# A change to a kernel

A Trainium2 kernel in raw Bass. Each change is traced through the code before it is run; then its result is given, and at the end why.

## The inputs

From the reference program:

~~~python
D_MODEL = 1024
BATCH = 1
SEQ = 128
DEPTH = 1
DEC_BATCH = 1
DEC_SEQ = 512
PAST_LEN = 256
GRID_W = 64
D_ATTN = D_MODEL // 2
HEAD_DIM = 64
N_HEADS_A = D_ATTN // HEAD_DIM
WIN_ROWS = 8
WIN_COLS = 16
D_POOL = D_MODEL // 4
POOL_WINDOWS = (2, 4, 8, 16)
POOL_GROUP_DIM = D_POOL // len(POOL_WINDOWS)
D_CONV = D_MODEL // 4
CONV_WIDTH = 31
D_MIX = D_ATTN + D_POOL + D_CONV
D_IN = 3 * D_ATTN + D_POOL + 2 * D_CONV
N_EXPERTS = 16
N_GROUPS = 4
EXPERTS_PER_GROUP = N_EXPERTS // N_GROUPS
TOP_K = 2
D_FF = 512
EPS = 1e-6
kernel_name = "hybrid_natten_pool_conformer_moe_diffusion_step"
_drawn_inputs = setup_inputs
def setup_inputs(seed: int = 0) -> dict:
    key = jax.random.key(seed)
    ks = jax.random.split(key, 32)
    def nrm(k, shape, s):
        return jax.random.normal(k, shape, jnp.float32) * s
    return {
        "x_prompt": nrm(ks[0], (BATCH, SEQ, D_MODEL), 1.0),
        "x_sample": nrm(ks[1], (DEC_BATCH, DEC_SEQ, D_MODEL), 1.0),
        "cache_k": nrm(ks[2], (DEC_BATCH, DEPTH, PAST_LEN, N_HEADS_A, HEAD_DIM), 1.0),
        "cache_v": nrm(ks[3], (DEC_BATCH, DEPTH, PAST_LEN, N_HEADS_A, HEAD_DIM), 1.0),
        "c": nrm(ks[4], (DEC_BATCH, D_MODEL), 1.0),
        "c_ctx": nrm(ks[5], (D_MODEL,), 1.0),
        "w_ada": nrm(ks[6], (DEPTH, D_MODEL, 6 * D_MODEL), 0.5 * D_MODEL ** -0.5),
        "b_ada": nrm(ks[7], (DEPTH, 6 * D_MODEL), 0.02),
        "norm1_g": 1.0 + nrm(ks[8], (DEPTH, D_MODEL), 0.1),
        "norm2_g": 1.0 + nrm(ks[9], (DEPTH, D_MODEL), 0.1),
        "w_in": nrm(ks[10], (DEPTH, D_MODEL, D_IN), D_MODEL ** -0.5),
        "w_out": nrm(ks[11], (DEPTH, D_MIX, D_MODEL), D_MIX ** -0.5),
        "rpb": nrm(ks[12], (DEPTH, N_HEADS_A, 2 * WIN_ROWS - 1, 2 * WIN_COLS - 1), 0.1),
        "pool_w": nrm(ks[13], (DEPTH, len(POOL_WINDOWS), POOL_GROUP_DIM, POOL_GROUP_DIM), POOL_GROUP_DIM ** -0.5),
        "pool_scale": 1.0 + nrm(ks[14], (DEPTH, D_POOL), 0.1),
        "conv_w": nrm(ks[15], (DEPTH, CONV_WIDTH, D_CONV), CONV_WIDTH ** -0.5),
        "conv_b": nrm(ks[16], (DEPTH, D_CONV), 0.02),
        "conv_ln_g": 1.0 + nrm(ks[17], (DEPTH, D_CONV), 0.1),
        "conv_ln_b": nrm(ks[18], (DEPTH, D_CONV), 0.02),
        "conv_pw_w": nrm(ks[19], (DEPTH, D_CONV, D_CONV), D_CONV ** -0.5),
        "conv_pw_b": nrm(ks[20], (DEPTH, D_CONV), 0.02),
        "w_router": nrm(ks[21], (D_MODEL, N_EXPERTS), D_MODEL ** -0.5),
        "b_router": nrm(ks[22], (N_EXPERTS,), 0.01),
        "moe_w_gate": nrm(ks[23], (DEPTH, N_EXPERTS, D_MODEL, D_FF), D_MODEL ** -0.5),
        "moe_w_up": nrm(ks[24], (DEPTH, N_EXPERTS, D_MODEL, D_FF), D_MODEL ** -0.5),
        "moe_w_down": nrm(ks[25], (DEPTH, N_EXPERTS, D_FF, D_MODEL), D_FF ** -0.5),
        "final_g": 1.0 + nrm(ks[26], (D_MODEL,), 0.1),
    }
def setup_inputs(seed=0):
    import zlib
    import numpy as np
    out = dict(_drawn_inputs(seed))
    spreads = {}
    factors = {'cache_k': 3.01,
     'rpb': 8.0,
     'pool_scale': 2.688,
     'conv_b': 6.061,
     'conv_ln_g': 2.879,
     'conv_ln_b': 6.258,
     'conv_pw_b': 8.0}
    for name, (base, spread) in spreads.items():
        noise = np.random.default_rng([zlib.crc32(name.encode()), seed]).standard_normal(out[name].shape)
        drawn = base * np.exp(spread * noise) if base else spread * noise
        out[name] = __import__('jax').numpy.asarray(drawn.astype(out[name].dtype))
    for name, factor in factors.items():
        out[name] = (out[name] * factor).astype(out[name].dtype)
    return out
~~~

## The kernel

This version passes the check below. Parts that the changes do not touch are left out, as marked.

~~~python
from contextlib import ExitStack
import numpy as np
import concourse.bass as bass
from concourse import mybir
from concourse.alu_op_type import AluOpType as ALU
ACT = mybir.ActivationFunctionType
F32 = mybir.dt.float32
U32 = mybir.dt.uint32
I32 = mybir.dt.int32
AX = mybir.AxisListType
P = 128
D = 1024
# ... lines 13 to 23 left out
NE, NG, EPG = 16, 4, 4
# ... lines 25 to 173 left out
def build(nc, t):
# ... lines 175 to 179 left out
    bank = [ctx.enter_context(nc.psum_tensor(f"bank{i}", [P, 512], F32)) for i in range(8)]
# ... lines 181 to 210 left out
    bc = ra[:, 0:4096].rearrange("p (b n) -> p b n", b=4)
# ... lines 212 to 233 left out
    before = rb[:, 13568 + 10 * NT:13568 + 10 * NT + (TT + 1) * NE]
# ... lines 235 to 255 left out
    fy = slots[:, :, :].rearrange("p a b -> p (a b)")[:, 0:2 * TT * D].rearrange("p (c k n) -> p c k n", c=TT, k=2)
# ... lines 257 to 264 left out
    S = {n: sem(n) for n in """cst_in rest_in w3_in vec_in cw_in small_in poolw_in cachek_in cachev_in rpb_in rpad_out rwin_out raw_in bc_in bc2_in
# ... lines 266 to 269 left out
        xt_full xt_evac_a xt_evac_d gu_full silu_done hid_done hidT_full hidT_evac_a hidT_evac_d y_full y_evac_a y_evac_d bcend_in
        sel_ready sel_full sel_evac_a sel_evac_d diag_ready sum_ready x2_ready ssq3_ready ms3_ready sqrt3_ready rms3_ready out_ready out_done
# ... lines 272 to 282 left out
        def link(ins):
            n[0] += 1
            ins.then_inc(S[name], 1)
            eng.wait_ge(S[name], n[0])
# ... lines 287 to 333 left out
    def _(sp):
# ... lines 335 to 392 left out
        def store(b, tile):
            sp.wait_ge(S["y_evac_a"], tile + 1)
            sp.wait_ge(S["y_evac_d"], tile + 1)
# ... lines 396 to 418 left out
            sp.wait_ge(S["gu_full"], tile * 2 + 1)
            load(b, 0, e)
            sp.wait_ge(S["gu_full"], tile * 2 + 2)
# ... lines 422 to 429 left out
            sp.wait_ge(S["gu_full"], tile * 2 + 1)
            load(b, 0, e)
            sp.wait_ge(S["gu_full"], tile * 2 + 2)
# ... lines 433 to 457 left out
        for c in range(TT):
            sp.wait_ge(S["out_ready"], c + 1)
            if c < 4:
                sp.dma_start(t["y_sample"][0, c * P:(c + 1) * P], fy[:, c, 1, :]).then_inc(S["out_done"], 16)
            else:
                sp.dma_start(t["y_prompt"][0], fy[:, c, 1, :]).then_inc(S["out_done"], 16)
        sp.wait_ge(S["out_done"], 16 * TT)
    @block.scalar
    def _(act):
        link = chained(act, "act_chain")
# ... lines 468 to 638 left out
        def h2_out_of_psum(i):
            for hf in range(2):
                b = filled(act, "hT", i, hf)
                evac(h2T[:, 4 * hf:4 * hf + 4, i * P:(i + 1) * P], b[:, :].rearrange("p (k n) -> p k n", k=4))
# ... lines 643 to 666 left out
        def tiles(i, b):
# ... lines 668 to 689 left out
            if turn(i, b) == NE - 1:
                sc.activation(ylast[:, 0:512], bank[4][:, :], ACT.Copy).then_inc(S["y_evac_a"], 1)
                act.wait_ge(S["y_full"], 2 * NE)
                sc.activation(ylast[:, 512:D], bank[5][:, :], ACT.Copy).then_inc(S["y_evac_d"], 1)
            else:
                sc.activation(yo[:, b, 0:w], bank[4][:, 0:w], ACT.Copy).then_inc(S["y_evac_a"], 1)
# ... lines 696 to 703 left out
        for d in range(TT):
            act.wait_ge(S["x2_ready"], d + 1)
            sc.activation(fy[:, d, 1, :], x[:, d, :], ACT.Square, accum_out=ss[:, 0, d:d + 1]).then_inc(S["ssq3_ready"], 1)
# ... lines 707 to 709 left out
    def _(dve):
        link = chained(dve, "dve_chain")
# ... lines 712 to 797 left out
            emptied(dve, "S", 8 * tile + 7)
# ... lines 799 to 822 left out
        def add_mixed(i, hf):
            if (i, hf) == (0, 0):
                dve.wait_ge(S["bc_in"], 16 * 4)
            b = filled(dve, "wo", i, hf)
            cols = slice(512 * hf, 512 * hf + 512)
            link(v.tensor_tensor(b[:, :], b[:, :], bc[:, 0 if i < 4 else 1, cols], ALU.mult))
            v.tensor_tensor(x[:, i, cols], x[:, i, cols], b[:, :], ALU.add).then_inc(S["evac_d"], 1)
# ... lines 830 to 845 left out
        for i in range(TT):
# ... lines 847 to 863 left out
            ins = v.scalar_tensor_tensor(h2[:, i % 2, :], x[:, i, :], ss[:, 2, i:i + 1],
                                         bc[:, 2, :] if i < 4 else bc2[:, 0, :], ALU.mult, ALU.mult)
# ... lines 866 to 1017 left out
        link(v.tensor_tensor(pairs, pairs, K("iota")[:, 2:NE].unsqueeze(1).to_broadcast([P, 14, 14]), ALU.mult))
        link(v.tensor_reduce(names[:, 1 + MAXOV:], pairs, AX.X, ALU.add))
        v.tensor_copy(oi[:, 0:1 + MAXOV + 14], names).then_inc(S["oi_ready"], 1)
        pf = ra[:, 4096:4160].rearrange("p (b n) -> p b n", b=2)
        for k in range(2):
            link(v.tensor_tensor(tmp, aff, hot[:, k], ALU.mult))
            link(v.tensor_reduce(wts[:, k, :], three(tmp), AX.X, ALU.add))
        link(v.tensor_tensor(pf[:, 1, 0:TT], wts[:, 0, :], wts[:, 1, :], ALU.add))
        link(v.reciprocal(pf[:, 1, 8:8 + TT], pf[:, 1, 0:TT]))
        for k in range(2):
            link(v.tensor_tensor(wts[:, k, :], wts[:, k, :], pf[:, 1, 8:8 + TT], ALU.mult))
        for b in range(2):
            dve.wait_ge(h2_out[b], 16 * (3 - b))
        v.tensor_tensor(diag, ident.unsqueeze(1).unsqueeze(1).to_broadcast([P, 2, TT, P]),
                        wts[:, :, :].unsqueeze(3).to_broadcast([P, 2, TT, P]), ALU.mult).then_inc(S["diag_ready"], 1)
        b = filled(dve, "table")
        evac(ridx[:, 2:NT], b[:, 2:NT])
        def xt_out(i, b):
            c = cap(turn(i, b))
            dve.wait_ge(S["xt_full"], i * 4 + (2 * b + 2))
            ge(dve, "gu_full", i * 4 + (2 * b - 2))
            v.tensor_copy(xt[:, b, 4:8, 0:c],
                          bank[1][:, :].rearrange("p (k n) -> p k n", k=4)[:, :, 0:c]).then_inc(S["xt_evac_d"], 1)
        def selection():
            mine = ov
            link(v.tensor_scalar(mine, til, float(VISIT[-1]), None, ALU.is_equal))
            link(v.tensor_tensor(mine, mine, wts[:, :, :], ALU.mult))
            hots = rowhot.rearrange("p (k i) n -> p k i n", k=2)
            link(v.tensor_tensor(hots, hots, mine.unsqueeze(3).to_broadcast([P, 2, TT, P]), ALU.mult))
            v.tensor_tensor(hots[:, 0], hots[:, 0], hots[:, 1], ALU.add).then_inc(S["sel_ready"], 1)
        def tiles(i, b):
            c = cap(turn(i, b))
            dve.wait_ge(S["silu_done"], i * 2 + (b + 1))
            dve.wait_ge(S["gu_full"], i * 4 + (2 * b + 2))
            ge(dve, "hidT_full", i * 4 + (2 * b - 2))
            for cols in {P: (slice(0, 256), slice(256, 512)), 96: (slice(0, 256), slice(256, 384)),
                         64: (slice(0, 128), slice(128, 256))}[c]:
                v.tensor_tensor(hid[:, b, cols], gs[:, b, cols], bank[3][:, cols], ALU.mult).then_inc(S["hid_done"], 1)
            if turn(i, b) == WTILE:
                dve.wait_ge(S["more_silu"], 1)
                v.tensor_tensor(hid2, gs2, bank[1][:, 0:P], ALU.mult).then_inc(S["more_hid"], 1)
            if turn(i, b) == 1:
                dve.wait_ge(S["sel_full"], 1)
                v.tensor_copy(picked[:, 512:NTOK], bank[5][:, 0:P]).then_inc(S["sel_evac_d"], 1)
            dve.wait_ge(S["hidT_full"], i * 4 + (2 * b + 2))
            ge(dve, "y_full", i * 4 + (2 * b - 2))
            a, w = {P: (256, 256), 96: (256, 128), 64: (128, 128)}[c]
            v.tensor_copy(hidT[:, b, a:a + w], bank[7][:, 0:w]).then_inc(S["hidT_evac_d"], 1)
            if turn(i, b) == WTILE:
                v.tensor_copy(hidT2, bank[7][:, 256:384]).then_inc(S["more_hidT_evac"], 1)
            xt_out(i + b, 1 - b)
            if turn(i, b) == 0:
                selection()
            if turn(i, b) == NE - 1:
                return
            dve.wait_ge(S["y_full"], i * 4 + (2 * b + 2))
            ge(dve, y_out[b], y_stored(i, b))
            a, w = (256, 256) if c == 64 else (512, 256 if c == 96 else 512)
            v.tensor_copy(yo[:, b, a:a + w], bank[5][:, 0:w]).then_inc(S["y_evac_d"], 1)
        over_tiles(dve, tiles)
        def mean_square(c):
            dve.wait_ge(S["ssq3_ready"], c + 1)
            v.tensor_scalar(ss[:, 0, c:c + 1], ss[:, 0, c:c + 1], 1.0 / D, EPS, ALU.mult, ALU.add).then_inc(S["ms3_ready"], 1)
        def inverse(c):
            dve.wait_ge(S["sqrt3_ready"], c + 1)
            v.reciprocal(ss[:, 2, c:c + 1], ss[:, 1, c:c + 1]).then_inc(S["rms3_ready"], 1)
        def finished(c):
            dve.wait_ge(S["rms3_ready"], c + 1)
            v.scalar_tensor_tensor(fy[:, c, 1, :], x[:, c, :], ss[:, 2, c:c + 1], bc[:, 2, :],
                                   ALU.mult, ALU.mult).then_inc(S["out_ready"], 1)
        dve.wait_ge(S["bcend_in"], 16 * 3)
        for c in range(FIRST):
            dve.wait_ge(fy_in[c], 32)
            link(v.tensor_scalar(fy[:, c, 1, :], fy[:, c, 1, :], wts[:, 1, c:c + 1], None, ALU.mult))
            link(v.scalar_tensor_tensor(fy[:, c, 0, :], fy[:, c, 0, :], wts[:, 0, c:c + 1], fy[:, c, 1, :], ALU.mult, ALU.add))
            link(v.tensor_tensor(fy[:, c, 0, :], fy[:, c, 0, :], bc[:, 0, :], ALU.mult))
            link(v.tensor_tensor(x[:, c, :], x[:, c, :], fy[:, c, 0, :], ALU.add))
        for c in range(TT):
            if c >= 1:
                mean_square(c - 1)
# ... lines 1098 to 1104 stand in the diff
            if c >= 1:
                finished(c - 1)
        mean_square(TT - 1)
        inverse(TT - 1)
        finished(TT - 1)
    @block.gpsimd
    def _(pool):
        link = chained(pool, "pool_chain")
        g = nc.gpsimd
        g.memset(cond[:, :, :], 0.0).then_inc(S["cond_zero"], 1)
        link(g.memset(rprow[0:120, :], 0.0))
        pool.dma_start(rprow[0:120, 0:31], t["rpb"][0].rearrange("h a b -> (h a) b")).then_inc(S["rpb_in"], 16)
        pool.dma_start(cwrow[0:2 * TAPS, :], t["conv_w"][0].rearrange("k (m p) -> (k m) p", p=P)).then_inc(S["cw_in"], 16)
        for name, rows in VR2:
            src = t[name]
            if len(src.shape) == 2:
                src = src[0]
            o = VO[name][0]
            pool.dma_start(cwrow[o:o + rows, :], src.rearrange("(a p) -> a p", p=P)).then_inc(S["cw_in"], 16)
        g.memset(poolw[:, :, :], 0.0).then_inc(S["rpad_ready"], 1)
        g.memset(vp[:, :, DH:DH + 1], 1.0).then_inc(S["ones_ready"], 1)
        g.memset(rc[:, 0:2 * LP], 0.0).then_inc(S["pads_ready"], 1)
        g.memset(cuts[11], 0.0).then_inc(S["zeros_ready"], 1)
        pool.wait_ge(S["rpad_ready"], 1)
        for q in range(4):
            a, m = 64 * (q % 2), q // 2
            pool.dma_start(poolw[a:a + 64, m, a:a + 64], t["pool_w"][0, q]).then_inc(S["poolw_in"], 16)
        pool.wait_ge(S["rpb_in"], 16)
        pool.dma_start(t["rpad"], rprow[0:120, :]).then_inc(S["rpad_out"], 16)
        filled(pool, "xT", TT - 1, 1)
        g.memset(re[:, 0:e0], 0.0).then_inc(S["pads_ready"], 1)
        def modulation(vec, a=0, n=KD):
            emptied(pool, "adT", 2 * vec + (a + n) // 4 - 1)
            m = mod[:, vec, :, a:a + n]
            def both(rows):
                return rows.unsqueeze(1).to_broadcast([P, 2, n])
            ins = g.tensor_tensor(m, m, both(V("b_ada")[:, 8 * vec + a:8 * vec + a + n]), ALU.add)
            if vec in (1, 4):
                link(ins)
                link(g.tensor_scalar(m, m, 1.0, None, ALU.add))
                ins = g.tensor_tensor(m, m, both(V("norm1_g" if vec == 1 else "norm2_g")[:, a:a + n]), ALU.mult)
            ins.then_inc(S["mod_ready"], 1)
        pool.wait_ge(S["evac_d"], 1)
        for a in (0, 4):
            modulation(0, a, 4)
            modulation(1, a, 4)
        pool.wait_ge(S["h_ready"], KD)
        g.tensor_copy(hT0[:, :, 0:64], hT[:, :, NLAT - 64:NLAT])
        g.tensor_copy(hT0[:, :, 64:128], hT[:, :, 0:64]).then_inc(S["h0_ready"], 1)
        pool.wait_ge(S["rpad_out"], 16)
        rp = t["rpad"].rearrange("(h a) w -> h a w", h=H)
        flat = t["rwin"].rearrange("q h a w -> (q h a w)")
        pool.wait_ge(S["zeros_ready"], 1)
        pool.dma_start(flat[0:8].unsqueeze(0), cuts[11][0:1, 0:8]).then_inc(S["rwin_out"], 16)
        pool.dma_start(flat[8 + 16384:24576].rearrange("(a b) -> a b", a=8), cuts[11][0:8, 0:1023]).then_inc(S["rwin_out"], 16)
        for qr in range(ROWS):
            pool.dma_start(flat[8 + 2048 * qr:8 + 2048 * qr + 2048].rearrange("(h a w) -> h a w", h=H, a=8),
                           rp[:, 7 - qr:15 - qr, 0:32]).then_inc(S["rwin_out"], 16)
        pool.wait_ge(S["rwin_out"], 16 * (ROWS + 2))
        for gq in range(2):
            for qc in range(GC):
                a = 15 - 8 * gq - qc
                pool.dma_start(cuts[8][64 * gq + 8 * qc:64 * gq + 8 * qc + 8, :],
                               flat[a:a + 16384].rearrange("(q n) -> q n", q=ROWS)).then_inc(S["raw_in"], 16)
        emptied(pool, "pac")
        seg = ((PADP, 0, NLAT), (CTXP + PADP, NLAT, NCTX))
        def mean(src, m, half):
            p = slice(64 * half, 64 * half + 64)
            for a, b, w in seg:
                link(g.tensor_scalar(df[p, m, b:b + w], src[p, m, a:a + w], K("invw")[p, m:m + 1], None, ALU.mult))
        pool.wait_ge(S["rest_in"], 16)
        link(g.tensor_tensor(s1[:, :, 1:LP], up[:, :, 0:LP - 1], up[:, :, 1:LP], ALU.add))
        mean(s1, 0, 0)
        link(g.tensor_tensor(s2[:, :, 2:LP - 1], s1[:, :, 1:LP - 2], s1[:, :, 3:LP], ALU.add))
        mean(s2, 0, 1)
        link(g.tensor_tensor(s1[:, :, 4:LP - 3], s2[:, :, 2:LP - 5], s2[:, :, 6:LP - 1], ALU.add))
        mean(s1, 1, 0)
        link(g.tensor_tensor(s2[:, :, 8:LP - 7], s1[:, :, 4:LP - 11], s1[:, :, 12:LP - 3], ALU.add))
        mean(s2, 1, 1)
        edge = K("edge").rearrange("p (m s n) -> p m s n", m=2, s=2)
# ... lines 1185 to 1215 left out
        for q, (vec, who) in enumerate(((0, 1), (0, 0), (2, 1), (1, 1))):
            pool.dma_start(bc[:, q, :], row(vec, who)).then_inc(S["bc_in"], 16)
# ... lines 1218 to 1220 left out
        for i in range(TT):
            if i < TT - 1:
                pool.wait_ge(S["hn_ready"], i + 1)
                g.tensor_tensor(h2[:, i % 2, :], h2[:, i % 2, :], bc[:, 3, :], ALU.add).then_inc(S["h2_ready"], 1)
# ... lines 1225 to 1228 left out
        for q, src in enumerate((row(3, 1), row(3, 0), t["final_g"].rearrange("(a n) -> a n", a=1).to_broadcast([P, D]))):
            pool.dma_start(bc[:, q, :], src).then_inc(S["bcend_in"], 16)
# ... lines 1231 to 1260 left out
        for c in range(TT):
            for k in range(2):
                g.indirect_dma_start(fy[:, c, k, :], None, t["yd"],
# ... lines 1264 to 1266 left out
    def _(pe):
# ... lines 1268 to 1304 left out
        for i in range(TT):
            pe.wait_ge(S["xn_ready"], i + 1)
            for hf in range(2):
                transposes(("xT", i, hf), [xn[:, i % 2, (4 * hf + q) * P:(4 * hf + q + 1) * P] for q in range(4)])
# ... lines 1309 to 1424 left out
        def project_out(i, hf):
            if not wo:
                wo.extend(slot("out", j).rearrange("p (k n) -> p k n", k=4) for j in range(2))
            b = take("wo", i, hf)
            for k in (4, 5, 6, 7, 0, 1, 2, 3):
                if (i, hf, k) == (0, 0, 0):
                    pe.wait_ge(S["mixed_ready"], 4)
                if (i, hf, k) == (4, 0, 0):
                    emptied(pe, "aT", 4)
                ins = mm(b[:, :], mT[:, k, i * P:(i + 1) * P], wo[k // 4][:, k % 4, 512 * hf:512 * hf + 512],
# ... lines 1435 to 1514 left out
        for i in range(1, TT + LAG):
# ... lines 1516 to 1518 left out
            if c >= 0:
# ... lines 1520 to 1523 left out
                for hf in range(2):
                    transposes(("hT", c, hf), [h2[:, c % 2, (4 * hf + q) * P:(4 * hf + q + 1) * P] for q in range(4)])
# ... lines 1526 to 1560 left out
        def xT(i, b, hf):
            if hf == 0:
# ... lines 1563 to 1566 left out
            for q in range(4):
                ins = nc.tensor.transpose(bank[hf][:, q * P:q * P + c], xg[0:c, b, 4 * hf + q:D:KD], ident[0:c, 0:c])
# ... lines 1569 to 1591 left out
        def down_rows(hf, wd, ht, lead):
            for f in range(FC):
                if lead and f == 2:
                    lead()
                ins = mm(bank[4 + hf][:, :], ht[:, f * P:(f + 1) * P], wd[:, f, 512 * hf:512 * hf + 512],
                         start=f == 0, stop=f == FC - 1)
            return ins
        def down_halves(to, wd, ht, a, w):
            for n, f in enumerate((0, 2, 1, 3)):
                for h in range(2):
                    o = f % 2 * P + f // 2 * 64
                    ins = mm(to[64 * h:64 * h + 64, 0:w], ht[:, o:o + 64], wd[:, f, 512 * h + a:512 * h + a + w],
                             start=n == 0, stop=n == FC - 1)
            return ins
        def down_quarters(to, wd, ht):
            for f in range(FC):
                for h in range(4):
                    ins = mm(to[32 * h:32 * h + 32, 0:256], ht[:, 256 + 32 * f:288 + 32 * f], wd[:, f, 256 * h:256 * h + 256],
# ... lines 1610 to 1623 left out
        def tiles(i, b):
# ... lines 1625 to 1631 left out
                pe.wait_ge(S["more_in"], 16)
                for q in range(KD):
                    ins = nc.tensor.transpose(bank[0][:, EXTRA * q:EXTRA * q + EXTRA], xg2[:, q:D:KD],
                                              ident[0:EXTRA, 0:EXTRA])
                ins.then_inc(S["more_xt"], 1)
            ge(pe, "hid_done", i * 4 + 2 * b)
            if c == P:
                ins = gate_up_rows(0, w, rows)
                if wide:
                    pe.wait_ge(S["more_xt_evac"], 1)
                    ins = gate_up_more(0, w)
                ins.then_inc(S["gu_full"], 1)
                w = weights(i, b, 1)
                ins = gate_up_rows(1, w, rows)
                if wide:
                    ins = gate_up_more(1, w)
                ins.then_inc(S["gu_full"], 1)
            elif c == 96:
                gate_up_halves(0, w, rows)
                gate_up_quarters(0, w, rows).then_inc(S["gu_full"], 1)
                w = weights(i, b, 1)
                gate_up_quarters(1, w, rows)
                gate_up_halves(1, w, rows).then_inc(S["gu_full"], 1)
            else:
                gate_up_halves(0, w, rows).then_inc(S["gu_full"], 1)
                w = weights(i, b, 1)
                gate_up_halves(1, w, rows).then_inc(S["gu_full"], 1)
            if turn(i, b) == 0:
                table()
            if wide:
                pe.wait_ge(S["more_silu"], 1)
            xT(i + b, 1 - b, 0)
            if turn(i, b) == 1:
                pe.wait_ge(S["sel_ready"], 1)
                pe.wait_ge(S["y_evac_a"], 1)
                pe.wait_ge(S["y_evac_d"], 1)
                for q in range(4):
                    nc.tensor.transpose(bank[4][:, q * P:(q + 1) * P], rowhot[:, q, :], ident)
                nc.tensor.transpose(bank[5][:, 0:P], rowhot[:, 4, :], ident).then_inc(S["sel_full"], 1)
            if turn(i, b) == WTILE + 1:
                pe.wait_ge(S["more_y_evac"], 1)
            ge(pe, "hidT_evac_a", i * 2 + b)
            ge(pe, "hidT_evac_d", i * 2 + b)
            for hf in range(2):
                pe.wait_ge(S["hid_done"], i * 4 + (2 * b + hf + 1))
                for n, f in enumerate({P: ((0, 1), (2, 3)), 96: ((0, 1), (2,)), 64: ((0,), (1,))}[c][hf]):
                    ins = nc.tensor.transpose(bank[6 + hf][:, n * P:(n + 1) * P], hid[:, b, f * P:(f + 1) * P], ident)
                if wide and hf == 1:
                    pe.wait_ge(S["more_hid"], 1)
                    ins = nc.tensor.transpose(bank[7][:, 256:384], hid2, ident)
                ins.then_inc(S["hidT_full"], 1)
            xT(i + b, 1 - b, 1)
            wd = weights(i, b, 2)
            if turn(i, b) == 0:
                emptied(pe, "table")
            if turn(i, b) == 1:
                pe.wait_ge(S["sel_evac_a"], 1)
                pe.wait_ge(S["sel_evac_d"], 1)
            ht = hidT[:, b, :]
            ge(pe, "y_evac_a", i * 2 + b)
            ge(pe, "y_evac_d", i * 2 + b)
            pe.wait_ge(S["hidT_evac_a"], i * 2 + (b + 1))
            if c == P:
                down_rows(0, wd, ht, lambda: pe.wait_ge(S["hidT_evac_d"], i * 2 + (b + 1))).then_inc(S["y_full"], 1)
                if wide:
                    pe.wait_ge(S["more_hidT_evac"], 1)
                    down_more(wd).then_inc(S["more_y"], 1)
                down_rows(1, wd, ht, None).then_inc(S["y_full"], 1)
            elif c == 96:
                down_halves(bank[4], wd, ht, 0, 512).then_inc(S["y_full"], 1)
                pe.wait_ge(S["hidT_evac_d"], i * 2 + (b + 1))
                down_quarters(bank[5], wd, ht).then_inc(S["y_full"], 1)
            else:
                pe.wait_ge(S["hidT_evac_d"], i * 2 + (b + 1))
                down_halves(bank[4], wd, ht, 0, 256).then_inc(S["y_full"], 1)
                down_halves(bank[5], wd, ht, 256, 256).then_inc(S["y_full"], 1)
        for hf in range(2):
            xT(0, 0, hf)
        keep_warm(4)
        over_tiles(pe, tiles)
        pe.wait_ge(S["diag_ready"], 1)
        keep_warm(4)
        for c in range(TT):
# ... lines 1715 to 1724 stand in the diff
                    pe.wait_ge(S["y_evac_d" if hf else "y_evac_a"], NE)
                mm(to[:, :], picked[:, c * P:(c + 1) * P], ylast[:, cols], start=c < FIRST, stop=True).then_inc(S["sum_ready"], 1)
    ctx.close()
_INS = ["x_prompt", "x_sample", "cache_k", "cache_v", "c", "c_ctx", "w_ada", "b_ada", "norm1_g", "norm2_g", "w_in",
        "w_out", "rpb", "pool_w", "pool_scale", "conv_w", "conv_b", "conv_ln_g", "conv_ln_b", "conv_pw_w",
        "conv_pw_b", "w_router", "b_router", "moe_w_gate", "moe_w_up", "moe_w_down", "final_g"]
_OUTS = [("y_prompt", (1, NCTX, D)), ("y_sample", (1, NLAT, D)), ("new_k", (1, 1, NCTX, H, DH)),
         ("new_v", (1, 1, NCTX, H, DH))]
_SCRATCH = [("h2d", (NTOK, D)), ("yd", (BIG * P, D)), ("modr", (64, P)), ("rpad", (120, 48)), ("rwin", (8, H, 8, 48))]
def kernel(**inputs):
    import numpy as _np
    import concourse.bacc as _bacc
    from concourse.bass_utils import run_bass_kernel_spmd as _run
    nc = _bacc.Bacc("TRN2", target_bir_lowering=False, num_devices=1)
    arrays, t = {}, {}
    for name in _INS + ["consts"]:
        a = shape_constants() if name == "consts" else _np.ascontiguousarray(inputs[name])
        arrays[f"in_{name}"] = a
        t[name] = nc.dram_tensor(f"in_{name}", a.shape, F32, kind="ExternalInput").ap()
    for name, shape in _OUTS:
        t[name] = nc.dram_tensor(f"out_{name}", shape, F32, kind="ExternalOutput").ap()
    for name, shape in _SCRATCH:
        t[name] = nc.dram_tensor(f"scratch_{name}", shape, F32, kind="Internal").ap()
    build(nc, t)
    r = _run(nc, [arrays], core_ids=[0])
    return tuple(r.results[0][f"out_{name}"] for name, _ in _OUTS)
~~~

## The check

Each version is built for the chip and then run in the instruction-level simulator with its race detector on. The run must end, and the outputs must be finite and agree with the reference within bounds. A version can fail by a data race, a semaphore race, a deadlock, NaN or inf, wrong values, a read of memory that it has not written, or a refusal by the build. The simulator fills memory that was never written with NaN and refuses most reads of bytes that still belong to an earlier tile. The race detector takes semaphore waits and drains, with what follows from them, as order. Queue order serves between TensorE's matmuls and transposes, except in the row-tile case below; on another engine it does not order a compute instruction's write after an earlier compute instruction's read, whatever the distance. It also counts as data races, when nothing orders them, two engines on one PSUM bank and 32-partition quadrant, reads included; two matmuls from different row tiles of one tiling mode into one bank and quadrant; and two Pool instructions in which different Q7 cores both read or both write the same 16 partitions, the cores being counted from each operand's start partition. A wait on an engine's compute instruction covers its earlier compute instructions. Most reads of SBUF or PSUM bytes last written under another tensor's name are refused, padding included.

## Change 1, to the kernel above

~~~diff
--- before.py
+++ after.py
@@ -1098,7 +1098,7 @@
             for hf in range(2):
                 dve.wait_ge(S["sum_ready"], 2 * c + hf + 1)
                 cols = slice(512 * hf, 512 * hf + 512)
-                link(v.tensor_tensor(fy[:, c, 0, cols], bank[(2, 6)[c % 2] + hf][:, :], bc[:, 0 if c < 4 else 1, cols], ALU.mult))
+                link(v.tensor_tensor(fy[:, c, 0, cols], bank[(2, 6, 0)[c % 3] + hf][:, :], bc[:, 0 if c < 4 else 1, cols], ALU.mult))
             if c >= 1:
                 inverse(c - 1)
             v.tensor_tensor(x[:, c, :], x[:, c, :], fy[:, c, 0, :], ALU.add).then_inc(S["x2_ready"], 1)
@@ -1715,10 +1715,10 @@
             if c >= FIRST:
                 pe.wait_ge(fy_in[c], 32)
             if c >= 2:
-                pe.wait_ge(S["x2_ready"], c - 1)
+                pe.wait_ge(S["x2_ready"], max(1, c - 2))
             for hf in range(2):
                 cols = slice(512 * hf, 512 * hf + 512)
-                to = bank[(2, 6)[c % 2] + hf]
+                to = bank[(2, 6, 0)[c % 3] + hf]
                 for q in range(2) if c >= FIRST else ():
                     mm(to[:, :], diag[:, q, c, :], fy[:, c, q, cols], start=q == 0, stop=False)
                 if c == 0:
~~~

### Trace

1. Hunk 1 (DVE): the read for `fy[:, c, 0, cols]` takes its bank from `(2, 6, 0)[c % 3] + hf` instead of `(2, 6)[c % 2] + hf`. Hunk 2 (PE): the wait on `x2_ready` for c >= 2 becomes `max(1, c - 2)` instead of `c - 1`. Hunk 3 (PE): `to` takes the same three-way bank choice. Banks 0 and 1 are new to this tail. No shape, semaphore or increment alters.

2. Trips. The loads of `y_sample` for c < 4 and `y_prompt` otherwise, with 512 + 128 tokens, give TT = 5. PE and DVE both get c=0: banks 2,3; c=1: 6,7; c=2: 0,1; c=3: 2,3; c=4: 6,7. Writer and reader use the same expression, so each sum is read where it was written.

3. New waits: c=2 waits for 1, c=3 for max(1,1) = 1, c=4 for 2. The old values were 1, 2, 3. Does each cover the earlier reader of its bank?
 - c=3 rewrites banks 2,3, which DVE read for tile 0. The increment `v.tensor_tensor(x[:, c, :], ...).then_inc(S["x2_ready"], 1)` comes after both reads of that tile, and each read is chained by `link`. Value 1 means tile 0 is done.
 - c=4 rewrites banks 6,7, read for tile 1; value 2 covers that.
 - c=2 needs no earlier tail tile for banks 0,1.
 The distance matches the three-bank rotation exactly.

4. Do banks 0 and 1 still have readers from the expert loop when c=2 starts? DVE's known reader there is `xt_out`, which copies `bank[1]`, plus the `hid2` product from `bank[1][:, 0:P]`. Both precede DVE's tail in its program. PE's wait for `x2_ready` >= 1 is met by a later DVE instruction, and a wait on an engine's compute instruction covers its earlier compute instructions. DVE is closed.

5. ACT is the other possible reader: its evacuation of `bank[0]` lies in left-out lines. At c=0 PE waits `y_evac_a` and `y_evac_d` for NE before the `picked` matmuls. In turn NE - 1 both increments are on ACT activations from banks 4 and 5, into `ylast`. The second follows every earlier turn's ACT work, and any bank 0 evacuation placed ahead of the `ylast` copies. PE's c=2 instructions come after those waits in its stream. The printed ACT tail after that is `Square` from `x` in SBUF, with no PSUM operand. Lines 696 to 703 are not visible, so the order rests on the printed increments.

6. Can a last `xT` prefetch touch banks 0,1 late? `xt_out(i + b, 1 - b)` has no visible guard in the last turn, and part of PE's `xT` is left out. If it runs, its transposes precede the tail on PE. DVE's copy is covered as in step 4. ACT's copy is covered if it precedes `ylast`, as DVE's `xt_out` precedes its own return.

7. PE against PE in banks 0,1: the earlier transposes with c = 64 or 96 rows and `keep_warm` are older TensorE work. The Trainium skill's tensor-engine page says MATMULs start and complete in program order; its PSUM page warns that different row tiles in one bank need software order. The partial-row transposes are followed by evacuations whose completion PE has seen by c=2, and the tail matmuls use 128 rows. `keep_warm`'s bank is left out; it runs on the same queue.

8. Does accumulation start cleanly in banks 0,1? For c >= FIRST the q=0 matmul has `start=q == 0` over all 512 columns; for c < FIRST the `picked` matmul has `start=c < FIRST`. The flag clears the `has_written` bits of the whole 2 KiB bank for the written quadrants, per the skill's PSUM page, so old transposed data does not enter. Each hf has its own bank, and groups do not interleave inside one.

9. Does the relaxed wait expose an SBUF operand? PE reads `diag`, `fy[:, c, q, cols]`, `picked` and `ylast`. The `fy` load is held by `fy_in[c]` at 32, for c >= FIRST. For c >= FIRST, DVE overwrites `fy[:, c, 0, cols]` only after `sum_ready` reaches 2c + hf + 1, which is the last matmul over those columns. `fy[:, c, 1, :]` is overwritten by ACT after `x2_ready` c + 1, which follows both halves. Indexing is by tile, so running one tile further ahead shares nothing.

10. Deadlock: c=3 and c=4 wait for smaller values than before, and DVE's production for tiles 0 and 1 depends only on sums 1 to 4, issued earlier on PE. No cycle can form. `sum_ready` keeps a single ordered producer, so its counts stay unambiguous.

11. Weighing: no fault is met. The riskiest new access is the PE write into banks 0,1 at c=2, closed by `x2_ready` >= 1 for DVE and by the two `y_evac` waits for ACT. The left-out ACT lines keep a small doubt. The forecast is a pass.

Verdict before the run: it passes the check (chance of passing: 90 in 100).

### Result

The version passed the check. It also gave the right result on a Trainium2 chip.

## Why change 1 passed

A near version failed with a data race:

~~~text
PsumBankConflict: PSUM bank conflict (core 0): PE WRITE(bank1) and the earlier DVE READ(bank1) both use PSUM bank 1, partitions 0-31, and nothing orders them: the earlier instruction is DVE instruction #486 and engine PE is only synchronized with DVE instructions through #485.
Prior Instruction I-2461 : DVE TensorCopy wait:S[gu_full]>=30 out=[dt.float32@rc_set+2560:[[5120, 128], [1, 512]]] in=[dt.float32@bank1_set:[[512, 128], [1, 512]]]  update:S[xt_evac_d]++1
[cut]
~~~

From that version to this one:

~~~diff
--- before.py
+++ after.py
@@ -1099,5 +1099,5 @@
                 dve.wait_ge(S["sum_ready"], 2 * c + hf + 1)
                 cols = slice(512 * hf, 512 * hf + 512)
-                link(v.tensor_tensor(fy[:, c, 0, cols], bank[(2, 6, 0, 4)[c % 4] + hf][:, :], bc[:, 0 if c < 4 else 1, cols], ALU.mult))
+                link(v.tensor_tensor(fy[:, c, 0, cols], bank[(2, 6, 0)[c % 3] + hf][:, :], bc[:, 0 if c < 4 else 1, cols], ALU.mult))
             if c >= 1:
                 inverse(c - 1)
@@ -1713,14 +1713,11 @@
         keep_warm(4)
         for c in range(TT):
-            if c == 3:
-                pe.wait_ge(S["y_evac_a"], NE)
-                pe.wait_ge(S["y_evac_d"], NE)
             if c >= FIRST:
                 pe.wait_ge(fy_in[c], 32)
-            if c >= 4:
-                pe.wait_ge(S["x2_ready"], c - 3)
+            if c >= 2:
+                pe.wait_ge(S["x2_ready"], max(1, c - 2))
             for hf in range(2):
                 cols = slice(512 * hf, 512 * hf + 512)
-                to = bank[(2, 6, 0, 4)[c % 4] + hf]
+                to = bank[(2, 6, 0)[c % 3] + hf]
                 for q in range(2) if c >= FIRST else ():
                     mm(to[:, :], diag[:, q, c, :], fy[:, c, q, cols], start=q == 0, stop=False)
~~~

The riskiest access is PE's first write into banks 0 and 1, at c = 2. DVE's last earlier read of bank 1 is the `xt_out` copy `v.tensor_copy(xt[:, b, 4:8, 0:c], bank[1]...)`, called in `tiles` after the `hidT` evacuation and before the return for turn `NE - 1`.

In that turn both `y_evac_a` and `y_evac_d` are incremented by ACT, from banks 4 and 5. PE's waits for `NE` therefore say nothing of that DVE copy. What covers it is `pe.wait_ge(S["x2_ready"], max(1, c - 2))` under `if c >= 2`: the increment sits on a DVE add later in program order, and by the check's rule a wait on an engine's compute instruction covers its earlier compute instructions.

The near version also took banks 0 and 1 at c = 2, but waited for `x2_ready` only from c = 4. Its message names this copy: DVE #486, TensorCopy from bank 1, updating `xt_evac_d`, with PE synchronized only through #485. That #485 is likely the `hidT` copy, which PE awaits through `hidT_evac_d`.

At c = 3 and c = 4 the values 1 and 2 cover tiles 0 and 1, the previous readers of banks 2,3 and 6,7. The Trainium skill's PSUM page makes an access by two engines to one bank and quadrant at the same time a hardware error.

The trace in hindsight. Step 4 decided it: `x2_ready` >= 1 is met by a DVE instruction later than `xt_out`'s bank 1 copy.

Step 1 counts three hunks; the diff has two, and the second holds both PE edits. Step 2 is false in "The loads of `y_sample`": those are stores from `fy` to DRAM; TT = 5 stands. Step 10 is false in "depends only on sums 1 to 4": before tile 1's `x2_ready`, DVE also passes `mean_square(0)` and `inverse(0)`, which wait for `ssq3_ready` and `sqrt3_ready` at 1 from ACT. ACT's `Square` for tile 0 waits, in the printed lines, only for `x2_ready` 1; the instruction behind `sqrt3_ready` is left out, but the run ended, so no cycle follows.

Steps 5 and 6 rested on left-out ACT lines and step 7 on `keep_warm`'s unseen bank. The pass settles these for the checker, and the near message supports step 6's late prefetch, with its wait `gu_full` >= 30.

To carry over. When a rotation of PSUM banks is widened onto banks an earlier phase used, find each other engine's last access there, read or write, and check that the writer is ordered after it, for example by a wait on that access or on a later compute instruction of that same engine. A wait on a semaphore that another engine increments in the last turn does not cover it, unless that engine has itself waited for the access.
